# Hybrid dilated and neighbourhood attention encoder layer with adaptive normalisation and feed-forward

A Trainium2 kernel in Tile, and a series of changes to it. Each change is traced through the code, then its result is given.

For its main products the kernel splits each fp32 operand into a float32r high part and its remainder, and `product` accumulates three matmuls per contraction step in PSUM. Adaptive-norm modulation is built four columns per weight group `j`, partly before and during the value projections and partly in the branch loop, and the scales `am1` and `am2` come from it. Two attention branches run head by head from a slot table, with staging through DRAM scratch, and their gated results feed the output projection. The feed-forward products use a seven-product Strassen scheme: `a_operands` prepares weight sums and generators made by `up_products` are driven by `advance`. Tile pools with tags and `bufs` counts hold the buffers, Tile derives the waits, and `manual_schedule` blocks keep the named engines in code order.

## The inputs

The reference program's inputs, by name, type and shape:

~~~text
x: float32 [1, 1024, 1024]
c: float32 [1, 1024]
w_ada: float32 [1, 1024, 6144]
b_ada: float32 [1, 6144]
g_mix: float32 [1, 1024]
w_in: float32 [1, 1024, 5120]
rel_bias: float32 [32, 8]
na_rpb: float32 [1, 8, 15, 31]
w_branch_dil: float32 [1, 512, 1024]
w_branch_na: float32 [1, 512, 1024]
w_out: float32 [1, 1024, 1024]
g_ffn: float32 [1, 1024]
w_up: float32 [1, 1024, 5632]
conv_w: float32 [1, 3, 5632]
conv_b: float32 [1, 5632]
w_down: float32 [1, 2816, 1024]
g_final: float32 [1024]
~~~

## The kernel

This version passes the check below. Parts that the changes do not touch are left out, as marked.

~~~python
import collections
import contextlib
import math
import itertools
import numpy as np
import concourse.bass as bass
from concourse import mybir
FT = mybir.dt.float32
FR = mybir.dt.float32r
AF = mybir.ActivationFunctionType
OP = mybir.AluOpType
PSUM = bass.MemoryType.PSUM
DRAM = bass.MemoryType.DRAM
S = 1024
D = 1024
KT = 8
FF = 22
EPS = 1e-6
NEG = -1e30
BIG = 3.0e38
G = 3
NA_T0 = (0, 2, 6, 10)
NA_NC = (6, 8, 8, 6)
def hybrid_encoder(tc, xT, c, w_ada, small, w_in, p1_bias, p23_bias, na_bias, ln2_mult, ident, w_br, w_out,
# ... lines 25 to 27 left out
    const = tc.alloc_tile_pool(name="const", bufs=1)
    wpool = tc.alloc_tile_pool(name="w", bufs=2)
    dram = tc.alloc_tile_pool(name="scr", bufs=1, space=DRAM)
    def f(ap):
        return ap.bitcast(FT)
    idt = const.tile([128, 128], FT, name="idt")
    sm = const.tile([128, 248], FT, name="sm")
    cs = const.tile([128, KT], FT, name="cs")
    act.dma_start(cs, c)
    act.dma_start(idt, ident)
    ones = const.tile([128, 1], FT, name="ones")
    dve.memset(ones, 1.0)
    ada = const.tile([128, 48], FT, name="ada")
    am1 = const.tile([128, KT], FT, name="am1")
    am2 = const.tile([128, KT], FT, name="am2")
    b_ada, g_mix, g_ffn, g_fin = sm[:, 0:48], sm[:, 48:56], sm[:, 56:64], sm[:, 64:72]
    conv = sm[:, 72:248].rearrange("p (j m) -> p j m", j=4)
    def split(raw, hi, lo, lo_eng):
        act.activation(hi, raw, AF.Copy)
        n, cols = raw.shape[1], math.prod(raw.shape[1:])
        step = n // 2 if lo_eng is pool and cols > 512 and n % 2 == 0 else n
        for i in range(0, n, step):
            lo_eng.tensor_tensor(lo[:, i:i + step], raw[:, i:i + step], f(hi)[:, i:i + step], OP.subtract)
    def w_load(src):
        raw = wpool.tile([128, KT, 128], FT, name="wraw")
        sp.dma_start(raw, src)
        return raw
    def w_split(raw, lo_eng):
        hi = wpool.tile([128, KT, 128], FR, name="whi")
        lo = wpool.tile([128, KT, 128], FR, name="wlo")
        split(raw, hi, lo, lo_eng)
        return hi, lo
    ahead = {}
    def weights(t, lo_eng):
        return w_split(ahead.pop(t) if t in ahead else w_load(w_in[t]), lo_eng)
    def product(psum, w, moving, k0=0, n=KT, ks=None):
        whi, wlo = w
        for k in ks or range(n):
            mhi, mlo = moving(k)
            pe.matmul(psum, whi[:, k0 + k], mhi, start=k == 0, stop=False)
            pe.matmul(psum, whi[:, k0 + k], mlo, start=False, stop=False)
            pe.matmul(psum, wlo[:, k0 + k], mhi, start=False, stop=k == n - 1)
    halves = [slice(0, 512), slice(512, 1024)]
    hpool = tc.alloc_tile_pool(name="h", bufs=1, side="right")
    h = {}
    ps_g = tc.alloc_tile_pool(name="psg", bufs=2, space=PSUM)
    qkpool = tc.alloc_tile_pool(name="qk", bufs=4)
    def wide_sums(dst, blocks, col, first=False):
        for m in range(4):
            cc = slice(m * 128, m * 128 + 128)
            pe.matmul(dst[:, cc], blocks[:, cc], col.to_broadcast([128, 128]), start=first and m == 0, stop=False,
                      skip_group_check=True)
    def every(p):
        return p.rearrange("p (t c) -> p t c", c=128)[:, :, 0]
    def add_sums(pcol, sq, first, last, n=4):
        for t in range(n):
            pe.matmul(pcol[:, t:t + 1], sq[:, t * 128:(t + 1) * 128], ones, start=first and t == 0,
                      stop=last and t == n - 1, skip_group_check=True)
    def rstd_of(pcol, n):
        r = wpool.tile([128, KT], FT, name="rs", bufs=2)
        dve.tensor_scalar(r[:, :n], pcol[:, :n], 1.0 / D, EPS, OP.mult, OP.add)
        act.activation(r[:, :n], r[:, :n], AF.Sqrt)
        dve.reciprocal(r[:, :n], r[:, :n])
        return r
    def bcast(r, psum_pool, tag, n=4, bufs=1):
        pb = psum_pool.tile([128, 512], FT, name="pbc", tag=tag, bufs=bufs)
        for t in range(n):
            pe.transpose(pb[:, t * 128:(t + 1) * 128], r[:, t:t + 1].to_broadcast([128, 128]), idt)
        return pb
    def h_tile(dtype=FR):
        return hpool.tile([128, 512], dtype, name="h", bufs=32)
    early = tc.alloc_tile_pool(name="early", bufs=1, reuse_waits="tile")
    ones_m = early.tile([128, 128], FT, name="om")
    dve.memset(ones_m, 1.0)
    adapool = tc.alloc_tile_pool(name="ada", bufs=1, reuse_waits="tile")
    work = tc.alloc_tile_pool(name="start", bufs=2, side="right", reuse_waits="tile")
    ps_n = tc.alloc_tile_pool(name="psn", bufs=1, space=PSUM, reuse_waits="tile")
    ps_s = tc.alloc_tile_pool(name="psst", bufs=1, space=PSUM, reuse_waits="tile")
# ... lines 106 to 108 left out
    def wada_tile(j):
        p, name, bufs = next(homes if j < 4 else later)
        return p.tile([128, 2, 512], FT, name=name, bufs=bufs)
    def pair_load(j, i):
        wt = wada_tile(j)
        sp.dma_start(wt, w_ada[j][:, 2 * i:2 * i + 2])
        return [wt[:, t] for t in range(2)]
# ... lines 116 to 127 left out
    def ada_sums(parts, pa=None, stop=True, n=4, new=None):
        first = pa is None
        if first:
            pa = new if new is not None else ps_s.tile([128, 512], FT, name="pada", bufs=1)
        for i, (w, col) in enumerate(parts):
            for m in range(n):
                pe.matmul(pa[:, m:m + 1], w[:, m * 128:(m + 1) * 128], col, start=first and i + m == 0,
                          stop=stop and i == len(parts) - 1 and m == n - 1, skip_group_check=True)
        return pa
    def ada_bias(c0, pa, n=4):
        cc = slice(c0, c0 + n)
        dve.tensor_tensor(ada[:, cc], pa[:, :n], b_ada[:, cc], OP.add)
    def fold(dst, acc, tmp):
        dve.transpose(tmp, acc)
        blocks = tmp.rearrange("p (c i) -> p c i", i=32)
        for i, d in enumerate(dst):
            n = 16 // len(dst)
            dve.tensor_reduce(d, blocks[:, n * i:n * i + n], mybir.AxisListType.X, OP.add)
    def folds_in(tile, n):
        pick, sums = tile[:, 0:32], tile[:, 32:32 + 16 * n].rearrange("p (j x) -> p j x", j=n)
        dve.tensor_reduce(pick, idt.rearrange("p (b i) -> p i b", i=32), mybir.AxisListType.X, OP.add)
        return pick, sums
    spare = [ada[:, 32:48]], [am1, am2]
    def fold_bias(c0, n, pa, pick, sums):
        for q in range(4):
            pe.matmul(pa[32 * q:32 * q + 32, :4 * n], pick, sums.rearrange("p j (m q) -> p (j m) q", q=4)[:, :, q],
                      start=True, stop=True, skip_group_check=True)
        ada_bias(c0, pa, 4 * n)
    def ada_rows(wt, acc, ts, first, last):
        for t in ts:
            col, dst = cs[:, t:t + 1], wt[t] if t == last else acc
# ... lines 159 to 162 left out
    def x_load(hf):
        x = []
        for k in range(0, KT, 2):
            if hf == 0:
                x2k = qkpool.tile([128, 2, 512], FT, name=("ks", "qb")[k // 6], bufs=(4, 2)[k // 6])
# ... lines 168 to 174 left out
    def square(x, acc, ks, e):
        for k in ks:
            sq = early.tile([128, 512], FT, name="mt", bufs=3) if k else acc
            act.activation(sq, x[k], AF.Square)
            if k:
                e.tensor_tensor(acc, acc, sq, OP.add)
    def norm_bcast(pcol):
        return bcast(rstd_of(pcol, 4), ps_n, "pbc")
    def modulate(x, hf, ks, pb):
# ... lines 184 to 193 left out
    def scaled(x, k):
# ... lines 195 to 198 left out
        return lambda: dve.tensor_tensor(lo, t, f(hi), OP.subtract)
    def warm(n, dst, fresh=False):
        for _ in range(n):
            pe.matmul(dst, ones_m, ones_m, start=fresh, stop=False, skip_group_check=True)
    def v_load(br, hv):
        return [w_load(w_in[(8, 20)[br] + 2 * hv + t]) for t in range(2)]
    def v_tiles():
        return tuple(work.tile([128, 2, KT, 256], FR, name=n, bufs=1) for n in ("vwh", "vwl"))
# ... lines 207 to 212 left out
    vb_c = dram.tile([S, 512], FT, name="vbc")
    g_scr = dram.tile([16, 128, S], FT, name="gs")
    st_scr = dram.tile([4, 64, 128], FT, name="sts")
    f_scr = dram.tile([4, 2, 2, S], FT, name="fcs")
    o_scr = [dram.tile([4, 128, S], FT, name=n) for n in ("oa", "ob")]
    v_scr = dram.tile([S + 9 * 128, 512], FT, name="v")
    va_s, va_b = v_scr[:S], v_scr[S:].rearrange("(j p) n -> j p n", j=9)
    vb_s = [v_scr[64 * sum(NA_NC[:cb]):64 * sum(NA_NC[:cb + 1])] for cb in range(4)]
    def v_product(st, w, p=None, ks=range(KT), fresh=True):
        hi, lo = w
        p = ps_s.tile([128, 512], FT, name="pv", bufs=3)[:, :256] if p is None else p
# ... lines 224 to 230 left out
    def v_wide(*sts):
        ps = [ps_s.tile([128, 512], FT, name="pv", bufs=3) if len(sts) == 1 else ps_g.tile([128, 512], FT, name="pj")
# ... lines 233 to 241 left out
    def v_out(br, st, p, c0=0, queue=sp):
        vs = work.tile([128, 512], FT, name="vs", bufs=2)[:, :p.shape[-1]]
        act.activation(vs, p, AF.Copy)
        queue.dma_start((va_s, vb_c)[br][st * 128:st * 128 + 128, c0:c0 + p.shape[-1]], vs)
    sig = wpool.tile([128, KT], FT, name="rs", bufs=2)
# ... lines 247 to 252 left out
    def half_load(raws, tiles, i):
        for raw, t in zip(raws, tiles):
            sp.dma_start(raw[:, 4 * i:4 * i + 4], w_in[t][:, 4 * i:4 * i + 4])
    def qk_split(i, lo_eng):
        for raw, (hi, lo), e in zip(qk_raw, qk_w, lo_eng):
            split(raw[:, 4 * i:4 * i + 4], hi[:, 4 * i:4 * i + 4], lo[:, 4 * i:4 * i + 4], e)
# ... lines 259 to 275 left out
    def v_products(hv, sts, ks):
        for st in sts:
            v_product(st, v_w[hv], pvs[hv][st], ks, st % 2 == 0)
    def v_banks():
        banks = [ps_s.tile([128, 512], FT, name="pv", bufs=3) for _ in range(2)]
        return [banks[st // 2][:, st % 2 * 256:st % 2 * 256 + 256] for st in range(4)]
    def qk_tiles():
        return [[qkpool.tile([128, S], FR, name=n) for _ in range(2)] for n in ("qs", "ks", "kl")] + [[]]
    def at_once(ns, one, two=lambda: None):
        one()
        two()
# ... lines 287 to 295 left out
        def one():
            for da, db, pp in parts:
                act.activation(da, pp, AF.Copy)
        def two():
            for da, db, pp in parts:
                dve.tensor_tensor(db, pp, f(da), OP.subtract)
# ... lines 302 to 312 left out
        def one(heads=(0, 1)):
            for kh, ll, pp in [parts[i] for i in heads]:
                act.activation(kh, pp, AF.Copy, scale=0.125)
# ... lines 316 to 331 left out
    def q_blocks(qk, i):
        q = qkpool.tile([128, S], FR, name="qb", bufs=2)
# ... lines 334 to 359 left out
    with tc.manual_schedule(engines={e.engine for e in (sp, act, dve, pool, pe)}):
# ... lines 361 to 363 left out
        qk_raw = [wpool.tile([128, KT, 128], FT, name="wraw") for _ in range(2)]
        half_load(qk_raw, (0, 4), 0)
        v_raw = [qkpool.tile([128, KT, 128], FT, name="kl") for _ in range(2)]
# ... lines 367 to 373 left out
        v_raw1 = [qkpool.tile([128, KT, 128], FT, name=n) for n in ("kl", "qs")]
        for t, raw in enumerate(v_raw1):
            sp.dma_start(raw, w_in[10 + t])
        qk_w = [[wpool.tile([128, KT, 128], FR, name=n) for n in ("whi", "wlo")] for _ in range(2)]
        v_all = v_tiles()
        v_w = [[t[:, hv] for t in v_all] for hv in range(2)]
        qk_psum = [ps_g.tile([128, 512], FT, name="pj") for _ in range(2)]
        acc = ps_s.tile([128, 512], FT, name="pv", bufs=3)
# ... lines 382 to 386 left out
        rt = wpool.tile([128, KT], FT, name="rs", bufs=2)
        r, eps = rt[:, :4], rt[:, 4:5]
        dve.memset(eps, EPS)
        total = early.tile([128, 512], FT, name="sq", bufs=2)
        for k in range(KT):
            sq = early.tile([128, 512], FT, name="mt", bufs=3) if k else total
# ... lines 393 to 395 left out
        pcol = ps_n.tile([128, 512], FT, name="pcol")
        wide_sums(pcol, total, ones, True)
        pa = ps_s.tile([128, 512], FT, name="pada", bufs=1)
# ... lines 399 to 405 left out
        pbs = early.tile([128, 512], FT, name="mt", bufs=3)
# ... lines 407 to 412 left out
        for q in range(4):
            ks = range(2 * q, 2 * q + 2)
            piece_bias(q, pa if q > 1 else every(pa))
            if q == 0:
                stage = [ps_n.tile([128, 512], FT, name=n) for n in ("pcol", "pbc")]
# ... lines 418 to 436 left out
            if q == 2:
                sqa = early.tile([128, 512], FT, name="sq", bufs=2)
# ... lines 439 to 442 left out
            if q == 0:
                qk_products((0,), range(2))
                pa = ps_s.tile([128, 512], FT, name="pada", bufs=1)
# ... lines 446 to 467 left out
        pcol = ps_n.tile([128, KT], FT, name="pcol")
# ... lines 469 to 476 left out
        stage = [ps_n.tile([128, 512], FT, name="pcol"), ps_s.tile([128, 512], FT, name="pv", bufs=3)]
# ... lines 478 to 480 left out
        v_raws = [v_load(1, 0), [qkpool.tile([128, KT, 128], FT, name=n) for n in ("qs", "ks")]]
        for t, raw in enumerate(v_raws[1]):
            sp.dma_start(raw, w_in[22 + t])
        v_steps = [(0, 4, 5), (0, 6), (0, 7), None] + [(1, st) for st in range(8)]
        row_ends = (4, 7, 10, 12, 14, 17, 19, 22, 24, 24)
        sums = {}
        def row_pairs(n0, n1):
            while due:
                j = due.pop(0)
                dst = [folds[1][:, j - 4]] if j < 8 else spare[j - 8]
                fold(dst, sums.pop(j), early.tile([128, 512], FT, name="mt", bufs=3))
            for n in range(n0, n1):
                j, i = pairs[n]
                if i == 0:
                    sums[j] = early.tile([128, 512], FT, name="sq", bufs=2)
                for t, w in enumerate(rows.pop(n), 2 * i):
                    col = cs[:, t:t + 1]
                    if t == 0:
                        dve.tensor_scalar(sums[j], w, col, None, OP.mult)
                    else:
                        dve.scalar_tensor_tensor(sums[j], w, col, sums[j], OP.mult, OP.add)
                if i == 3:
                    due.append(j)
                if n + 7 < len(pairs):
                    rows[n + 7] = pair_load(*pairs[n + 7])
        def va_load(head, vr):
            cc = slice(64 * head, 64 * head + 64)
            sp.dma_start(vr[:, 0:8], va_s.rearrange("(t p) n -> p t n", p=128)[:, :, cc])
            sp.dma_start(vr[:, 8:15], va_b[1:8].rearrange("j p n -> p j n")[:, :, cc])
            for x_, j in ((0, 0), (64, 8)):
                sp.dma_start(vr[x_:x_ + 64, 15], va_b[j, 0:64, cc])
        def v_raw(load, head):
            vv = sm_pool.tile([128, 16, 128], FR, name="vv")
            load(head, f(vv[:, :, 64:128]))
            return vv
        def dil_loads(head):
            bt = sm_pool.tile([128, 896], FT, name="bias", bufs=2)
            sp.dma_start(bt[:, 0:512], p1_bias[head])
            sp.dma_start(bt[:, 512:896], p23_bias[head])
            return bt, v_raw(va_load, head)
        done_rows = 0
        folds = folds_in(early.tile([128, 512], FT, name="mt", bufs=3), 4)
        due = []
        for n, step in enumerate(v_steps[:10]):
            if step is None:
# ... lines 526 to 528 left out
                ps = [ps_g.tile([128, 512], FT, name="pj") for _ in range(2)]
# ... lines 530 to 538 left out
            else:
                p = v_wide(*step[1:])
            row_pairs(done_rows, row_ends[n])
            if step is not None:
                for st, pp in zip(step[1:], p):
                    v_out(step[0], st, pp, queue=act)
            done_rows = row_ends[n]
        act.activation(wpool.tile([128, KT], FT, name="rs", bufs=2), cs, AF.Exp)
        row_pairs(24, 24)
        fold_bias(16, 4, ps_s.tile([128, 512], FT, name="pada", bufs=1), *folds)
        adapool.release()
        early.release()
        sm_pool = tc.alloc_tile_pool(name="sm", bufs=2, reuse_waits="tile")
        lnm = sm_pool.tile([128, 384], FT, name="lnm", bufs=1)
# ... lines 553 to 571 left out
    ps_l = tc.alloc_tile_pool(name="psl", bufs=2, space=PSUM, reuse_waits="tile")
    ps_a = tc.alloc_tile_pool(name="psa", bufs=2, space=PSUM, reuse_waits="tile")
    def finish_o(po, dst):
        act.activation(dst, po[64:128], AF.Copy)
        dve.tensor_tensor(dst, po[0:64], dst, OP.add)
# ... lines 577 to 582 left out
    def window(t, t0, n=1):
        if t0 is None:
            return t.rearrange("p (r x t) -> p x r t", r=4, x=16)[:, 0:16:15]
        return t.rearrange("p (r t) -> p r t", r=4)[:, :, t0:t0 + 32 * n].rearrange("p r (c t) -> p c r t", c=n)
    def softmax(d, bias, pp, mi, li):
        dve.tensor_tensor_reduce(pp, d, bias, -1.0, BIG, OP.add, OP.min, mi)
        act.activation(pp, pp, AF.Exp, bias=mi, scale=-1.0, accum_out=li)
    gspool = tc.alloc_tile_pool(name="gs", bufs=2, side="right", reuse_waits="tile")
    at_pool = tc.alloc_tile_pool(name="at", bufs=2, reuse_waits="tile")
    def split_t(pt, m=128, n=512):
        th, tl = (at_pool.tile([128, 512], FR, name=x_, bufs=3) for x_ in ("th", "tl"))
# ... lines 594 to 596 left out
    side, second, count, credit = collections.deque(), collections.deque(), [0, 0], [0]
    def aside(ns, one=lambda: None, two=lambda: None):
        side.append((ns, one, two))
        count[0] += 1
        return count[0]
    def flush():
        while second:
            second.popleft()()
            count[1] += 1
    def emit():
        ns, one, two = side.popleft()
        one()
        second.append(two)
        return ns
# ... lines 611 to 620 left out
    def finish(po, dst):
        o_marks.append(aside(600, lambda: act.activation(dst, po[64:128], AF.Copy),
                             lambda: dve.tensor_tensor(dst, po[0:64], dst, OP.add)))
    o_marks, o_count = [], [0]
    def o_tile():
# ... lines 626 to 628 left out
        return ps_a.tile([128, 512], FT, name="O")
# ... lines 630 to 632 left out
            def one(i=i):
                act.activation(hi[:, i:i + n], raw[:, i:i + n], AF.Copy)
                pool.tensor_tensor(lo[:, i:i + n], raw[:, i:i + n], f(hi)[:, i:i + n], OP.subtract)
            mark = aside(600, one)
        return mark
    slots = collections.defaultdict(lambda: {"first": [], "O": [], "T": [], "late O": [], "S": [], "last": [], "W": []})
    def at(slot, phase, job, *args):
        slots[slot][phase].append((job, args))
    class DilHead:
        def __init__(self, pair, pr, i, s0, u, st):
            self.pair = pair
            self.pr, self.i, self.u, self.st, self.head = pr, i, u, st, 2 * pr + i
# ... lines 645 to 662 left out
        def load(self):
            loads[self.head] = dil_loads(self.head)
# ... lines 665 to 670 left out
        def far_scores(self, r):
# ... lines 672 to 674 left out
            s = ps_l.tile([128, 512], FT, name="S")
            P = self.P[r] = sm_pool.tile([128, 2, 256], FT, name="P", bufs=5)
# ... lines 677 to 686 left out
        def far_turn(self, r):
            P = self.P.pop(r)
            pt = ps_a.tile([128, 512], FT, name="T")
# ... lines 690 to 706 left out
        def near_scores(self, n):
# ... lines 708 to 710 left out
            s = ps_l.tile([128, 512], FT, name="S")
            P = sm_pool.tile([128, 2, 256], FT, name="P", bufs=5)
# ... lines 713 to 726 left out
        def near_turn(self, js):
            pt = ps_a.tile([128, 512], FT, name="T")
# ... lines 729 to 756 left out
    class DilPair:
        def __init__(self, pr):
            self.pr, s0 = pr, 16 * pr
            at(s0, "first", self.begin) if pr else self.begin()
            for i in range(2):
                DilHead(self, pr, i, s0 + 8 * i, lambda: self.u, lambda: self.st)
            at(s0 + 17, "T", self.turn)
            at(s0 + 20, "last", self.factors)
            at(s0 + 21, "last", self.shares)
            for n, g, z in ((25, 1, 0), (26, 1, 1), (29, 0, 0), (30, 0, 1)):
                at(s0 + n, "last", self.weigh, g, z)
            at(s0 + 31, "first", self.merge)
        def begin(self):
            self.u = [at_pool.tile([128, S], FT, name=n) for n in ("u1", "u23")]
            self.st = sm_pool.tile([128, 4, 2, 8], FT, name="st")
        def turn(self):
            pt = ps_a.tile([128, 512], FT, name="T")
            pe.transpose(pt[:64, :128], self.st.rearrange("p s i b -> p (s i b)"), idt)
            return lambda: self.rows(pt)
        def rows(self, pt):
            rows = at_pool.tile([64, 128], FT, name="fs", bufs=1)
            dve.tensor_copy(rows, pt[:64, :128])
            sp.dma_start(st_scr[self.pr], rows)
            self.fs = at_pool.tile([64, 4, 32], FT, name="fs", bufs=1)
# ... lines 781 to 785 left out
        def factors(self):
            fs = self.fs
            self.fa = fa = at_pool.tile([64, 2, 32], FT, name="fa", bufs=1)
            self.fl = fl = at_pool.tile([64, 32], FT, name="fl", bufs=1)
# ... lines 790 to 810 left out
        def load(self, g, z):
            fb = self.fb[g, z] = at_pool.tile([128, 512], FT, name="fb")
            sp.dma_start(fb, f_scr[self.pr, g][:, 512 * z:512 * z + 512].rearrange("i (o n) -> i o n", o=1)
                         .to_broadcast([2, 64, 512]))
        def weigh(self, g, z):
            ensure(self.done)
            dst = self.u[g][:, 512 * z:512 * z + 512]
# ... lines 818 to 828 left out
    class NaHead:
        def __init__(self, head, s0):
            self.head, self.i = head, head % 2
            self.a = slice(64 * self.i, 64 * self.i + 64)
# ... lines 833 to 844 left out
        def load(self):
            if self.i == 0:
                oTs[self.head // 2] = at_pool.tile([128, S], FT, name=("u1", "u23")[self.head // 2 % 2])
            self.st = at_pool.tile([128, 2, 8], FT, name="stb")
            self.vv = v_raw(vb_load, self.head)
        def prepare(self):
            for part in ((96, slice(0, 4)), (128, slice(4, 12)), (96, slice(12, 16))):
                self.mark = aside(500, lambda part=part: v_tile(self.vv, (part,)))
        def bias(self, cb):
            kn = 48 * NA_NC[cb]
            bt = self.bt[cb] = sm_pool.tile([128, 896], FT, name="bias", bufs=2)
            sp.dma_start(bt[:, :2 * kn], na_bias[self.head][:, na_col[cb]:na_col[cb] + 2 * kn])
        def scores(self, cb):
# ... lines 858 to 863 left out
            P = self.P[cb] = sm_pool.tile([128, 2, 384], FT, name="P", bufs=5)
            for R in range(2):
                s = ps_l.tile([128, 512], FT, name="S")
# ... lines 867 to 882 left out
        def turn(self, pair, y):
# ... lines 884 to 887 left out
            pt = ps_a.tile([128, 512], FT, name="T")
# ... lines 889 to 907 left out
            def one():
                for dst, pv in parts:
                    act.activation(dst, pv[64:128], AF.Copy)
# ... lines 911 to 916 left out
    def fill_steps():
# ... lines 918 to 927 left out
        for n, (t, kind, to) in enumerate(jobs):
            ensure(w_mark)
            if n + 1 < len(jobs):
                w_next = [wpool.tile([128, KT, 128], FR, name=x_) for x_ in ("whi", "wlo")]
# ... lines 932 to 936 left out
            for hf in range(2):
                ensure(marks[-2])
                p = ps_g.tile([128, 512], FT, name="pj")
                for k in range(KT):
                    q_step(int(kind == "q" and to > 3), p, w, hf, k)
                    if k == KT - 1:
                        if kind == "g":
                            def out(p=p, to=to, hf=hf):
                                g = gspool.tile([128, 512], FT, name="gs")
# ... lines 946 to 967 left out
    def run(jobs):
        return [job(*args) for job, args in jobs]
# ... lines 970 to 997 left out
    opool = tc.alloc_tile_pool(name="o", bufs=1, reuse_waits="tile")
    o = [[opool.tile([128, 4, S], FR, name=f"o0{n}") for n in ("hi", "lo")]]
    work = tc.alloc_tile_pool(name="gate", bufs=1, reuse_waits="tile")
    o.append([work.tile([128, 4, S], FR, name=f"o1{n}") for n in ("hi", "lo")])
    g2 = g_scr.rearrange("(b m) p s -> m p b s", b=2)
    gates, ws, w_raw = {}, {}, {}
    def gate_load(i):
        gates[i] = work.tile([128, 2, 512], FT, name="g", bufs=3)
        sp.dma_start(gates[i], g2[i // 2][:, :, halves[i % 2]])
    def o_split(br, pr, hf):
        hi, lo = (t[:, pr, halves[hf]] for t in o[br])
        raw = opool.tile([128, 512], FT, name="oraw", bufs=6)
# ... lines 1010 to 1012 left out
    def gate_start():
        for i in range(2):
            gate_load(i)
        act.activation(gates[0], gates[0], AF.Sigmoid)
    def first_split():
        ws[0] = w_split(w_raw[0], pool)
# ... lines 1019 to 1022 left out
    def opener(job, *args):
        two = []
        aside(500, lambda: two.append(job(*args)), lambda: two[0] and two[0]())
# ... lines 1026 to 1038 left out
    ps = tc.alloc_tile_pool(name="ps", bufs=1, space=PSUM, reuse_waits="tile")
    for name in ("pcol", "pbc"):
        ps.tile([128, 512], FT, name=name)
    mxpool = tc.alloc_tile_pool(name="mx", bufs=1, side="right", reuse_waits="tile")
    def half_tile(dtype=FT):
        return mxpool.tile([128, 512], dtype, name="x2", bufs=16)
    def load_x(src, hf, m):
        x = half_tile()
        sp.dma_start(x, src[m][:, halves[hf]])
        return x
    x2 = [[], []]
    mpool = tc.alloc_tile_pool(name="mg", bufs=1, side="right", reuse_waits="tile")
    ms = [mpool.tile([128, KT, S], FR, name=n) for n in ("mhi", "mlo")]
# ... lines 1052 to 1055 left out
    def row_load(n):
        j, t = late[n]
        rows[n] = opool.tile([128, 512], FT, name="oraw", bufs=6)
        sp.dma_start(rows[n], w_ada[j][:, t])
    def row_add(n):
        j, t = late[n]
        w, col = rows.pop(n), cs[:, t:t + 1]
        if t == 0:
            sums[j] = ps.tile([128, 512], FT, name="pcol")
            dve.tensor_scalar(sums[j], w, col, None, OP.mult)
        else:
            dst = w if t == KT - 1 else sums[j]
            dve.scalar_tensor_tensor(dst, w, col, sums[j], OP.mult, OP.add)
            sums[j] = dst
        if t == KT - 1:
            held = [d for x in spare for d in x] if j == 10 else []
            n = 3 if held else 1
            folds = folds_in(opool.tile([128, 512], FT, name="oraw", bufs=6), n)
            to = folds[1].rearrange("p j x -> p (j x)")
            for c, d in zip((0, 16, 24), held):
                act.activation(to[:, c:c + d.shape[1]], d, AF.Copy)
            fold([folds[1][:, n - 1]], dst, opool.tile([128, 512], FT, name="oraw", bufs=6))
            def then():
                fold_bias(4 * (j + 1 - n), n, ps.tile([128, 512], FT, name="pbc"), *folds)
                if n > 1:
                    dve.scalar_tensor_tensor(am2, ada[:, 32:40], 1.0, g_ffn, OP.add, OP.mult)
            return then
        return lambda: None
    row_load(0)
    for i in range(2 * KT):
        m, hf = divmod(i, 2)
        cols = halves[hf]
        if hf == 0 and m + 2 < KT:
            w_raw[m + 2] = w_load(w_br[m + 2])
# ... lines 1090 to 1101 left out
        then = row_add(i)
        p = []
        for br in range(2):
            p.append(ps.tile([128, 512], FT, name="pj", bufs=6))
            product(p[br], ws[m], lambda k: [t[:, k, cols] for t in o[br]], 4 * br, 4)
        then()
        g = gates.pop(i)
        dve.tensor_tensor(g[:, 0], p[0], g[:, 0], OP.mult)
        dve.tensor_tensor(p[1], p[1], g[:, 1], OP.mult)
# ... lines 1111 to 1116 left out
    def operand(t, hi, lo, lo_eng):
        act.activation(hi, t, AF.Copy)
        lo_eng.tensor_tensor(lo, t, f(hi), OP.subtract)
    STEPS = (("11", "B11"), ("S2", "T2"), ("S1", "T1"), ("S3", "T3"), ("12", "B21"), ("S4", "B22"), ("22", "T4"))
    names = tuple(b for _, b in STEPS)
    def a_operands(raw, n, work, st, lo_eng=pool, last=False, w_at=0, spot=None, apart=False, s4_at=0):
        spot = spot or big
        a11, a12, a21, a22 = raw[0][:, 0], raw[0][:, 1], raw[1][:, 0], raw[1][:, 1]
        ws = spot([128, 2, n, 128])
        S2, S1 = ws[:, 0], ws[:, 1]
        S4 = S1 if apart else a12
        def pair(src, names, hi, lo, eng=pool):
            split(src, hi, lo, eng)
            for i, name in enumerate(names):
                st[name] = (hi[:, i], lo[:, i])
        pool.tensor_tensor(S1, a21, a22, OP.add)
        pool.tensor_tensor(S2, S1, a11, OP.subtract)
        pool.tensor_tensor(a21, a11, a21, OP.subtract)
        def outer(at):
            if w_at == at:
                hi, lo = (wpool.tile([128, KT, 128], FR, name=t).rearrange("p (a b) m -> p a b m", a=2)[:, :, :n]
                          for t in ("whi", "wlo"))
                pair(raw[0], ("11", "12"), hi, lo, lo_eng)
        def s_tiles():
            pools = [work(t) for t in ("wsh", "wsl")]
            return [p.tile([128, 2, 4, 128], FR, name=t, bufs=b)[:, :, :n] for (p, b), t in zip(pools, ("wsh", "wsl"))]
        outer(0)
        yield
        if s4_at == 2:
            pool.tensor_tensor(S4, a12, S2, OP.subtract)
        pair(ws, ("S2", "S1"), *s_tiles())
        if w_at != 3 and not s4_at:
            dve.tensor_tensor(S4, a12, S2, OP.subtract)
        yield
        if s4_at == 3:
            pool.tensor_tensor(S4, a12, S2, OP.subtract)
        pair(raw[1], ("S3", "22"), *s_tiles())
        yield
        outer(3)
        if w_at == 3:
            dve.tensor_tensor(S4, a12, S2, OP.subtract)
        if last:
            p, b = work("wsl")
            s4 = p.tile([128, 2, 4, 128], FR, name="wsl", bufs=b)[:, :, :n]
        else:
            s4 = spot([128, 2, n, 128], FR)
        pair((ws if apart else raw[0])[:, 1:2], ("S4",), s4[:, 0:1], s4[:, 1:2])
        yield
    def products(st, n, moving, done, seq=range(7), in_psum=False, hold=None, spare=None):
        p, c = {}, {}
        def bank(x_):
            p[x_] = ps.tile([128, 512], FT, name="pj", bufs=6)
            return p[x_]
        def tmp(x_):
            c[x_] = hold[0] if hold and x_ == "t" else wide()
            return c[x_]
# ... lines 1173 to 1207 left out
    def reserve(tile_pool, tags):
        for name, size, bufs in tags:
            tile_pool.tile([128, size // 4], FT, name=name, bufs=bufs)
    keep = tc.alloc_tile_pool(name="keep", bufs=1, reuse_waits="tile")
    reserve(keep, (("wc", 2048, 5), ("big", 4096, 9)))
    def wide(dtype=FT):
        return keep.tile([128, 512], dtype, name="wc", bufs=5)
    def big(shape, dtype=FT):
        return keep.tile(shape, dtype, name="big", bufs=9)
# ... lines 1217 to 1219 left out
    def moved(n, k, src, then=None, direct=None, home=None):
        hi, lo = home or op_home(n, k)
        copy = src
        if direct is None:
            copy = ps.tile([128, 512], FT, name="stage", tag=next(stages))
# ... lines 1225 to 1230 left out
    def a_load(i):
        ra = big([128, S])
        sp.dma_start(ra, a_scr[i])
        return ra
    def b_operands(g0, mov):
# ... lines 1236 to 1244 left out
        for n, src in (("B11", 0), ("T2", 1), ("T1", None), ("T3", 0), ("B21", 2), ("B22", 3), ("T4", 2)):
            mov[n] = []
            for k in range(G):
                b11, t2, b21, b22 = b[k]
                def then(copy):
                    if n == "T2":
                        dve.tensor_tensor(b11, copy, b11, OP.subtract)
                    if n == "B21":
                        dve.tensor_tensor(b21, copy, t2, OP.subtract)
# ... lines 1254 to 1268 left out
    def acc(m, hf, src):
        xx = x3[m, hf]
        dve.scalar_tensor_tensor(xx, src, ada[:, 40 + m:41 + m], xx, OP.mult, OP.add)
    jobs = [(g0, q) for g0 in range(0, 9, G) for q in range(4)]
    def down_load(g0, q):
        raw = []
        for i in range(2):
            if i == 0 and q % 2:
                r = work.tile([128, 2, G, 128], FT, name="xr", bufs=1)
            else:
                r = wpool.tile([128, KT, 128], FT, name="wraw").rearrange("p (a b) m -> p a b m", a=2)[:, :, :G]
# ... lines 1280 to 1282 left out
    oppool = tc.alloc_tile_pool(name="ops", bufs=1, reuse_waits="tile")
    op_pools = {n: (oppool, 8) for n in ("B11", "B21", "T4")}
    def op_home(n, k):
        p, bufs = op_pools[n] if (n, k) != ("T4", 2) else (up1, 1)
        t = p.tile([128, 2, 512], FR, name="op", bufs=bufs)
        return t[:, 0], t[:, 1]
    ops = {n: [op_home(n, k) for k in range(4)] for n in ("B11", "B21")}
    x_scr = dram.tile([KT, 128, S], FT, name="xs")
    a_scr = dram.tile([FF, 128, S], FT, name="as")
# ... lines 1292 to 1294 left out
    def shifted(src, b, hi, lo):
        act.activation(hi, src, AF.Identity, bias=b)
        dve.scalar_tensor_tensor(lo, src, b, f(hi), OP.add, OP.subtract)
    def out_tile(hf, m, sqa, scaled):
        cols = halves[hf]
        w = out_w.pop()
        if hf + m < KT:
            out_w.append(w_split(w_load(w_out[(m + 1) % KT]), pool))
        p = ps.tile([128, 512], FT, name="pj", bufs=6)
        product(p, w, lambda k: [t[:, k, cols] for t in ms])
        xx = x2[hf][m]
        dve.scalar_tensor_tensor(xx, p, ada[:, 16 + m:17 + m], xx, OP.mult, OP.add)
        sp.dma_start(x_scr[m][:, cols], xx)
        sq = sqa if m == 0 else wide()
        if m == KT - 1:
            dve.tensor_tensor(sq, xx, xx, OP.mult)
        else:
            act.activation(sq, xx, AF.Square)
        act.activation(scaled, xx, AF.Copy, scale=am2[:, m:m + 1])
        if 0 < m < KT - 1 or m and hf == 0:
            (dve if hf and m > 2 or m == KT - 1 else pool).tensor_tensor(sqa, sqa, sq, OP.add)
        return sq
    def up_load(t):
        raw = []
        for i in range(2):
            r = big([128, KT, 128]) if t in (0,) or t > 1 and t % 2 else wpool.tile([128, KT, 128], FT, name="wraw")
            sp.dma_start(r, w_up[t + FF * i])
            raw.append(r.rearrange("p (a b) m -> p a b m", a=2))
        return raw
    raw = [big([128, 2, 512]) for _ in range(4)]
    m1 = [raw[k // 2][:, k % 2] for k in range(KT)]
    sqa = wide()
    out_w = [ws.pop(KT)]
    for m in range(KT):
        out_tile(0, m, sqa, m1[m])
    pcol = ps.tile([128, 512], FT, name="pcol")
    add_sums(pcol, sqa, True, True)
    bc = bcast(rstd_of(pcol, 4), ps, "pbc")
    for k in range(KT):
        dve.tensor_tensor(m1[k], m1[k], bc, OP.mult)
        shifted(m1[k], shift2[:, k:k + 1], *ops[("B11", "B21")[k // 4]][k % 4])
    m2 = []
    sqa = wide()
    sts = [{} for _ in range(FF)]
    up1 = tc.alloc_tile_pool(name="up1", bufs=2, reuse_waits="tile")
    reserve(up1, (("wsh", 4096, 2), ("wsl", 4096, 2), ("op", 4096, 1)))
    s_homes = {n: itertools.cycle([(up1, 2)] * 2 + [None]) for n in ("wsh", "wsl")}
    def s_home(n):
        return next(s_homes[n]) or (up2[0], 1)
# ... lines 1344 to 1367 left out
    oppool2 = tc.alloc_tile_pool(name="ops2", bufs=1, side="right", reuse_waits="tile")
# ... lines 1369 to 1372 left out
    work = tc.alloc_tile_pool(name="up", bufs=2, reuse_waits="tile")
# ... lines 1374 to 1376 left out
    def extra(shape, dtype=FT):
        return work.tile(shape, dtype, name="xb", bufs=2)
    def conv_in(y, t, hf, src):
        act.activation(y[:, halves[hf]], src, AF.Identity, bias=conv[:, 3, t:t + 1], scale=conv[:, 1, t:t + 1])
    def conv_taps(y, t, ph):
        w0, w2 = conv[:, 0, t:t + 1], conv[:, 2, t:t + 1]
        def tap(dst, src, wt):
            dve.scalar_tensor_tensor(y[:, dst], src, wt, y[:, dst], OP.mult, OP.add)
# ... lines 1385 to 1390 left out
    def up_products(t, st, seq=range(7)):
# ... lines 1392 to 1416 left out
        def store():
            sp.dma_start(a_scr[t], ys[0])
        return products(st, 4, lambda n, k: late[n][k] if n in late else ops[n][k], done,
                        seq, hold=held if t == 2 else None,
                        spare=None if t == FF - 1 else
                        lambda: ps.tile([128, 512], FT, name="stage", tag=next(stages)))
# ... lines 1423 to 1426 left out
    gens = [up_products(t, sts[t], (0, 4, 1, 2, 3, 5, 6)) for t in range(3)]
    def advance(g):
        for j in g:
            if j >= 0:
                return j
    pcol = ps.tile([128, 512], FT, name="pcol")
# ... lines 1433 to 1444 left out
    def t_split(n, k, src, b):
        shifted(src, b, *ops[n][k])
    with tc.manual_schedule(engines={act.engine, dve.engine, pool.engine}):
        def scale(k):
            dve.tensor_tensor(m2[k], m2[k], bc, OP.mult)
        def t2_sum(k):
            dve.tensor_tensor(t2[k], m2[k], m1[k], OP.add)
        def t2_split(k):
            t_split("T2", k, t2[k], shift2[:, 4 + k:5 + k])
        def t1_sum(k):
            dve.tensor_tensor(m1[k], m2[4 + k], t2[k], OP.subtract)
        def t1_split(k):
            operand(m1[k], *ops["T1"][k], dve)
# ... lines 1458 to 1475 left out
        t1_split(0)
        scale(6)
        t1_split(1)
        t1_sum(2)
        t1_sum(3)
        t1_split(2)
# ... lines 1482 to 1484 left out
        next(prep[1])
        for k in range(4):
            late["B22"].append((half_tile(FR), half_tile(FR)))
            shifted(m2[4 + k], shift2[:, 4 + k:5 + k], *late["B22"][k])
        late["T4"] = [(half_tile(FR), half_tile(FR)) for _ in range(4)]
        for k in range(5):
            if k < 4:
                dve.tensor_tensor(m1[4 + k], m1[4 + k], t2[k], OP.subtract)
                act.activation(late["T4"][k][0], m1[4 + k], AF.Copy)
            if k > 0:
                hi, lo = late["T4"][k - 1]
                dve.tensor_tensor(lo, m1[3 + k], f(hi), OP.subtract)
    def both():
        for g in gens[:2]:
            advance(g)
    both()
    raw[2] = up_load(2)
    both()
    both()
    next(prep[1])
    raw[3] = up_load(3)
    nxt = a_operands(raw.pop(2), 4, s_home, sts[2], w_at=None, spot=extra)
    next(nxt)
    both()
    next(nxt)
    both()
# ... lines 1511 to 1538 left out
    def x3_load(q):
        for m, hf in ((q + 4, 1), (q, 0), (q, 1), (q + 4, 0)):
            x3[m, hf] = load_x(x_scr, hf, m)
# ... lines 1542 to 1565 left out
    def end_weights(m):
        raw = wpool.tile([128, KT, 128], FT, name="wraw")
        sp.dma_start(raw[:, :4].rearrange("p (a b) m -> p a b m", a=2),
                     w_down[m].rearrange("p (a b) m -> p a b m", a=2)[:, :, 9:11])
        w = big([128, 2, 4, 128], FR)
        split(raw[:, :4], w[:, 0], w[:, 1], dve)
        return w[:, 0], w[:, 1]
    def end_norm(hf, cs, bc, m):
        xx = x3[m, hf][:, cs]
        dve.scalar_tensor_tensor(xx, xx, g_fin[:, m:m + 1], bc, OP.mult, OP.mult)
        sp.dma_start(out[m][:, halves[hf]][:, cs], xx)
    eps = am1[:, 5:6]
    pool.memset(eps, EPS)
    end_w = {m: end_weights(m) for m in range(2)}
    before = None
    with tc.manual_schedule(engines={dve.engine}):
        for hf, cs in ((0, slice(0, 512)), (1, slice(0, 256)), (1, slice(256, 512))):
            n = cs.stop - cs.start
            late = []
            for m in range(KT):
                if hf == 0 and m + 2 < KT:
                    end_w[m + 2] = end_weights(m + 2)
                p = ps.tile([128, 512], FT, name="pj", bufs=6)[:, :n]
                product(p, end_w[m], lambda i: [t[:, cs] for t in ends[hf, i]], n=4)
                xx = x3[m, hf][:, cs]
                dve.scalar_tensor_tensor(xx, p, ada[:, 40 + m:41 + m], xx, OP.mult, OP.add)
                if before and 1 <= m < (5 if cs.start else KT):
                    end_norm(*before, m - 1)
                sq = wide()[:, :n]
                act.activation(sq, xx, AF.Square)
                if m == 0:
                    sqa = sq
                elif m < (7 if cs.start == 0 else 5):
                    pool.tensor_tensor(sqa, sqa, sq, OP.add)
                else:
                    late.append(sq)
            if before:
                for m in range(4 if cs.start else KT - 1, KT):
                    end_norm(*before, m)
            pcol = ps.tile([128, 512], FT, name="pcol")
            late.insert(0, sqa)
            for i, sq in enumerate(late):
                add_sums(pcol, sq, i == 0, i == len(late) - 1, n // 128)
            r = wpool.tile([128, KT], FT, name="rs", bufs=2)[:, :n // 128]
            act.activation(r, pcol[:, :n // 128], AF.Sqrt, bias=eps, scale=1.0 / D)
            dve.reciprocal(r, r)
            before = hf, cs, bcast(r, ps, "pbc", n // 128)[:, :n]
        bc2 = bcast(r, ps, "pj", 2, 6)[:, :n]
        hf, cs, bc = before
        xs = {m: x3[m, hf][:, cs] for m in range(KT)}
        bs = wide()[:, :n]
        for m in (4, 5):
            act.activation(xs[m], xs[m], AF.Copy, scale=g_fin[:, m:m + 1])
        act.activation(bs, bc2, AF.Copy)
        ys = {m: wide().rearrange("p (t s) -> p t s", t=2) for m in (4, 0, 2, 6)}
        for i in range(2):
            pool.tensor_tensor(ys[4][:, i], xs[4 + i], bs, OP.mult)
        dst = out[:, :, halves[hf]][:, :, cs]
        for m in (0, 1, 2, 3, 6, 7):
            dve.scalar_tensor_tensor(ys[m // 2 * 2][:, m % 2], xs[m], g_fin[:, m:m + 1], bc, OP.mult, OP.mult)
            if m % 2:
                sp.dma_start(dst[m - 1:m + 1].rearrange("t p s -> p t s"), ys[m - 1])
            if m == 6:
                act.dma_start(dst[4:6].rearrange("t p s -> p t s"), ys[4])
    for p in (oppool2, mxpool, work, up1, oppool, keep, ps, dram, wpool, const):
        p.release()
_POS = np.array([4 * t + r for r in range(4) for t in range(256)])
# ... lines 1633 to 1642 left out
    def window(u0, u1):
        r, u = np.divmod(np.arange(4 * (u1 - u0)), u1 - u0)
        rel = 4 * (u0 + u - 16 - p % 32) + r - p // 32
        return np.where(np.abs(rel) <= 64, _bucket(rel), 32)
# ... lines 1647 to 1667 left out
def _rows(w):
    k, n = w.shape[0] // 128, w.shape[1] // 128
    return w.reshape(k, 128, n, 128).transpose(2, 1, 0, 3)
def _cols(v):
    return v.reshape(-1, 128).T
def _layout(x, c, w_ada, b_ada, g_mix, w_in, rel_bias, na_rpb, w_branch_dil, w_branch_na, w_out, g_ffn, w_up, conv_w,
            conv_b, w_down, g_final):
    neg = np.full((8, 1), NEG, np.float32)
# ... lines 1676 to 1698 left out
def kernel(**inputs):
# ... lines 1700 to 1705 left out
    args = {k: nc.dram_tensor(k, v.shape, mybir.dt.from_np(v.dtype), kind="ExternalInput").ap()
            for k, v in arrays.items()}
    out = nc.dram_tensor("out", (KT, 128, S), FT, kind="ExternalOutput").ap()
# ... lines 1709 to 1716 left out
~~~

## The check

Each version is built for the chip and then run in the instruction-level simulator with its race detector on. The run must end, and the outputs must be finite and agree with the reference within bounds. A version can fail by a data race (a PSUM bank conflict among them), a semaphore race, a deadlock, NaN or inf, wrong values, a read of memory that it has not written, or a refusal by the build. The simulator fills memory that was never written with NaN and refuses most reads of bytes that still belong to an earlier tile. Tile gives a tile its slot at its first write; tiles of one tag take their slots in the order in which the code first writes them, while other ready work may be reordered; a deadlock over slots is found when the kernel is built.

## Change 1, to the kernel above

~~~diff
--- before.py
+++ after.py
@@ -763,8 +763,8 @@
             at(s0 + 17, "T", self.turn)
             at(s0 + 20, "last", self.factors)
             at(s0 + 21, "last", self.shares)
-            for n, g, z in ((25, 1, 0), (26, 1, 1), (29, 0, 0), (30, 0, 1)):
-                at(s0 + n, "last", self.weigh, g, z)
+            for n, (g, z) in enumerate(((1, 0), (1, 1), (0, 0), (0, 1))):
+                at(s0 + 24 + 2 * n, "last", self.weigh, g, z)
             at(s0 + 31, "first", self.merge)
         def begin(self):
             self.u = [at_pool.tile([128, S], FT, name=n) for n in ("u1", "u23")]
@@ -1067,20 +1067,6 @@
             dst = w if t == KT - 1 else sums[j]
             dve.scalar_tensor_tensor(dst, w, col, sums[j], OP.mult, OP.add)
             sums[j] = dst
-        if t == KT - 1:
-            held = [d for x in spare for d in x] if j == 10 else []
-            n = 3 if held else 1
-            folds = folds_in(opool.tile([128, 512], FT, name="oraw", bufs=6), n)
-            to = folds[1].rearrange("p j x -> p (j x)")
-            for c, d in zip((0, 16, 24), held):
-                act.activation(to[:, c:c + d.shape[1]], d, AF.Copy)
-            fold([folds[1][:, n - 1]], dst, opool.tile([128, 512], FT, name="oraw", bufs=6))
-            def then():
-                fold_bias(4 * (j + 1 - n), n, ps.tile([128, 512], FT, name="pbc"), *folds)
-                if n > 1:
-                    dve.scalar_tensor_tensor(am2, ada[:, 32:40], 1.0, g_ffn, OP.add, OP.mult)
-            return then
-        return lambda: None
     row_load(0)
     for i in range(2 * KT):
         m, hf = divmod(i, 2)
@@ -1099,12 +1085,14 @@
             ws[m + 1] = w_split(w_raw[m + 1], pool)
         if i + 1 < 2 * KT:
             row_load(i + 1)
-        then = row_add(i)
+        row_add(i)
         p = []
         for br in range(2):
             p.append(ps.tile([128, 512], FT, name="pj", bufs=6))
             product(p[br], ws[m], lambda k: [t[:, k, cols] for t in o[br]], 4 * br, 4)
-        then()
+        if i % 8 == 7:
+            j = late[i][0]
+            ada_bias(4 * j, ada_sums([(sums.pop(j), ones)], new=ps.tile([128, 512], FT, name="pbc")))
         g = gates.pop(i)
         dve.tensor_tensor(g[:, 0], p[0], g[:, 0], OP.mult)
         dve.tensor_tensor(p[1], p[1], g[:, 1], OP.mult)
@@ -1478,29 +1466,40 @@
         t1_split(1)
         t1_sum(2)
         t1_sum(3)
+        advance(gens[0])
         t1_split(2)
         t1_split(3)
         for k in range(4):
             t_split("T3", k, m2[k], dshift[:, k:k + 1])
+            if k == 1:
+                advance(gens[1])
+        advance(gens[0])
         next(prep[1])
         for k in range(4):
             late["B22"].append((half_tile(FR), half_tile(FR)))
             shifted(m2[4 + k], shift2[:, 4 + k:5 + k], *late["B22"][k])
         late["T4"] = [(half_tile(FR), half_tile(FR)) for _ in range(4)]
-        for k in range(5):
-            if k < 4:
-                dve.tensor_tensor(m1[4 + k], m1[4 + k], t2[k], OP.subtract)
-                act.activation(late["T4"][k][0], m1[4 + k], AF.Copy)
-            if k > 0:
-                hi, lo = late["T4"][k - 1]
-                dve.tensor_tensor(lo, m1[3 + k], f(hi), OP.subtract)
+        def t4_high(k):
+            dve.tensor_tensor(m1[4 + k], m1[4 + k], t2[k], OP.subtract)
+            act.activation(late["T4"][k][0], m1[4 + k], AF.Copy)
+        def t4_low(k):
+            hi, lo = late["T4"][k]
+            dve.tensor_tensor(lo, m1[4 + k], f(hi), OP.subtract)
+        t4_high(2)
+        advance(gens[1])
+        advance(gens[0])
+        t4_high(0)
+        t4_high(1)
+        t4_low(0)
+        t4_low(1)
+        t4_low(2)
+        t4_high(3)
+        advance(gens[1])
+        t4_low(3)
     def both():
         for g in gens[:2]:
             advance(g)
-    both()
     raw[2] = up_load(2)
-    both()
-    both()
     next(prep[1])
     raw[3] = up_load(3)
     nxt = a_operands(raw.pop(2), 4, s_home, sts[2], w_at=None, spot=extra)
~~~

The change respaces the `weigh` slots, replaces `row_add`'s closing fold with `ada_sums` and `ada_bias` per `j`, and interleaves `advance` calls with the operand preparation. Two things are to be checked: whether each `weigh` finds its `fb` tile loaded at its new slot, and whether `ada[:, 32:40]` and `am2` still receive their final values before `out_tile` uses `am2`.

`weigh` is registered at `s0 + 24`, 26, 28 and 30 in place of 25, 26, 29 and 30. The `(g, z)` pairs keep their order and all stand before `merge` at `s0 + 31`. `fb` is filled by the `sp.dma_start` in `load`, and the order from that write to its reader is a tile dependency. The respaced reads thus wait for their loads.

In `row_pairs`, `fold` for `j == 8` fills `ada[:, 32:48]`, and for `j == 9` it fills `am1` and `am2`. These are parked partial sums: each covers the 32 partitions of one quadrant and has no bias. The removed lines copied them as `held`, ran `fold_bias` over three groups into `ada[:, 32:44]`, and formed `am2` from `ada[:, 32:40]` and `g_ffn`.

The new `ada_bias(4 * j, ...)` runs only at `i == 7` and `i == 15`, four columns each, so `ada[:, 32:40]` keeps partial sums. `am2` keeps them too, and `out_tile` multiplies by `scale=am2[:, m:m + 1]`. Every byte is written and finite, so the run ends with a wrongly scaled feed-forward input.

Verdict: it gives wrong values.

Result: the version gave wrong values.

~~~text
output 0 (1, 1024, 1024): relative error 9.838e-01 (under 2e-2 is asked for); farthest at (0, 864, 127): -3.520132541656494 for -84.90587615966797
~~~

## Change 2, to the kernel above

~~~diff
--- before.py
+++ after.py
@@ -1589,44 +1589,35 @@
                 product(p, end_w[m], lambda i: [t[:, cs] for t in ends[hf, i]], n=4)
                 xx = x3[m, hf][:, cs]
                 dve.scalar_tensor_tensor(xx, p, ada[:, 40 + m:41 + m], xx, OP.mult, OP.add)
-                if before and 1 <= m < (5 if cs.start else KT):
+                if before and m >= 1:
                     end_norm(*before, m - 1)
                 sq = wide()[:, :n]
                 act.activation(sq, xx, AF.Square)
                 if m == 0:
                     sqa = sq
-                elif m < (7 if cs.start == 0 else 5):
+                elif m < 6:
                     pool.tensor_tensor(sqa, sqa, sq, OP.add)
                 else:
                     late.append(sq)
             if before:
-                for m in range(4 if cs.start else KT - 1, KT):
+                for m in range(KT - 1, KT):
                     end_norm(*before, m)
             pcol = ps.tile([128, 512], FT, name="pcol")
             late.insert(0, sqa)
             for i, sq in enumerate(late):
                 add_sums(pcol, sq, i == 0, i == len(late) - 1, n // 128)
-            r = wpool.tile([128, KT], FT, name="rs", bufs=2)[:, :n // 128]
-            act.activation(r, pcol[:, :n // 128], AF.Sqrt, bias=eps, scale=1.0 / D)
-            dve.reciprocal(r, r)
-            before = hf, cs, bcast(r, ps, "pbc", n // 128)[:, :n]
-        bc2 = bcast(r, ps, "pj", 2, 6)[:, :n]
+            before = hf, cs, bcast(rstd_of(pcol, n // 128), ps, "pbc", n // 128)[:, :n]
         hf, cs, bc = before
-        xs = {m: x3[m, hf][:, cs] for m in range(KT)}
-        bs = wide()[:, :n]
-        for m in (4, 5):
-            act.activation(xs[m], xs[m], AF.Copy, scale=g_fin[:, m:m + 1])
-        act.activation(bs, bc2, AF.Copy)
-        ys = {m: wide().rearrange("p (t s) -> p t s", t=2) for m in (4, 0, 2, 6)}
-        for i in range(2):
-            pool.tensor_tensor(ys[4][:, i], xs[4 + i], bs, OP.mult)
-        dst = out[:, :, halves[hf]][:, :, cs]
-        for m in (0, 1, 2, 3, 6, 7):
-            dve.scalar_tensor_tensor(ys[m // 2 * 2][:, m % 2], xs[m], g_fin[:, m:m + 1], bc, OP.mult, OP.mult)
-            if m % 2:
-                sp.dma_start(dst[m - 1:m + 1].rearrange("t p s -> p t s"), ys[m - 1])
-            if m == 6:
-                act.dma_start(dst[4:6].rearrange("t p s -> p t s"), ys[4])
+        y = {m: wide().rearrange("p (t s) -> p t s", t=2) for m in range(0, KT, 2)}
+        for m in range(KT):
+            yy, xx = y[m // 2 * 2][:, m % 2], x3[m, hf][:, cs]
+            if m < 8:
+                dve.scalar_tensor_tensor(yy, xx, g_fin[:, m:m + 1], bc, OP.mult, OP.mult)
+            else:
+                act.activation(xx, xx, AF.Copy, scale=g_fin[:, m:m + 1])
+                pool.tensor_tensor(yy, xx, bc, OP.mult)
+        for m in (0,2,4,6):
+            (act if m == 2 else sp).dma_start(out[m:m + 2, :, halves[hf]][:, :, cs].rearrange("t p s -> p t s"), y[m])
     for p in (oppool2, mxpool, work, up1, oppool, keep, ps, dram, wpool, const):
         p.release()
 _POS = np.array([4 * t + r for r in range(4) for t in range(256)])
~~~

The change computes the final norm's factor with `rstd_of`, gives two squares per pass to `late`, and writes the last columns through four `y` tiles stored at the end. Two things are to be checked: whether the five `wc` slots suffice for `sqa`, the `late` squares and the `y` tiles, and whether no GpSimd instruction that reads `bc` in PSUM is emitted.

`reserve` and `wide` give tag `wc` five slots. In each pass the `m == 0` square is `sqa`. Squares 1 to 5 are free once `pool.tensor_tensor` has added them, and squares 6 and 7 go to `late`, so `add_sums` counts all eight once and three tiles are held until its matmuls. The four `y` tiles are first written by instructions that read `bc`, which depends through `rstd_of` on those same matmuls. No `add_sums` needs a `y`, and four tiles fit in five slots. The previous `bc` is read for `m - 1` = 0 to 6 in the loop and for 7 after it, ahead of the next `bcast`.

`KT` is 8, so `if m < 8` is true for every `m` in `range(KT)` and the `pool.tensor_tensor(yy, xx, bc, OP.mult)` under `else` is never emitted. The page "PSUM — Partial Sum Buffer" of the Trainium skill allows VectorE one PSUM tensor input: here that is `bc`, while `xx` is in SBUF and `g_fin` is a per-partition scalar. The four stores take two planes each, so all eight are written.

Verdict: it passes the check.

Result: the version passed the check.

## Change 3, to the kernel above

This one passes the check and is taken as given; later changes start from it.

~~~diff
--- before.py
+++ after.py
@@ -1478,29 +1478,40 @@
         t1_split(1)
         t1_sum(2)
         t1_sum(3)
+        advance(gens[0])
         t1_split(2)
         t1_split(3)
         for k in range(4):
             t_split("T3", k, m2[k], dshift[:, k:k + 1])
+            if k == 1:
+                advance(gens[1])
+        advance(gens[0])
         next(prep[1])
         for k in range(4):
             late["B22"].append((half_tile(FR), half_tile(FR)))
             shifted(m2[4 + k], shift2[:, 4 + k:5 + k], *late["B22"][k])
         late["T4"] = [(half_tile(FR), half_tile(FR)) for _ in range(4)]
-        for k in range(5):
-            if k < 4:
-                dve.tensor_tensor(m1[4 + k], m1[4 + k], t2[k], OP.subtract)
-                act.activation(late["T4"][k][0], m1[4 + k], AF.Copy)
-            if k > 0:
-                hi, lo = late["T4"][k - 1]
-                dve.tensor_tensor(lo, m1[3 + k], f(hi), OP.subtract)
+        def t4_high(k):
+            dve.tensor_tensor(m1[4 + k], m1[4 + k], t2[k], OP.subtract)
+            act.activation(late["T4"][k][0], m1[4 + k], AF.Copy)
+        def t4_low(k):
+            hi, lo = late["T4"][k]
+            dve.tensor_tensor(lo, m1[4 + k], f(hi), OP.subtract)
+        t4_high(2)
+        advance(gens[1])
+        advance(gens[0])
+        t4_high(0)
+        t4_high(1)
+        t4_low(0)
+        t4_low(1)
+        t4_low(2)
+        t4_high(3)
+        advance(gens[1])
+        t4_low(3)
     def both():
         for g in gens[:2]:
             advance(g)
-    both()
     raw[2] = up_load(2)
-    both()
-    both()
     next(prep[1])
     raw[3] = up_load(3)
     nxt = a_operands(raw.pop(2), 4, s_home, sts[2], w_at=None, spot=extra)
~~~

## Change 4, on top of change 3

~~~diff
--- before.py
+++ after.py
@@ -485,10 +485,6 @@
         row_ends = (4, 7, 10, 12, 14, 17, 19, 22, 24, 24)
         sums = {}
         def row_pairs(n0, n1):
-            while due:
-                j = due.pop(0)
-                dst = [folds[1][:, j - 4]] if j < 8 else spare[j - 8]
-                fold(dst, sums.pop(j), early.tile([128, 512], FT, name="mt", bufs=3))
             for n in range(n0, n1):
                 j, i = pairs[n]
                 if i == 0:
@@ -499,8 +495,6 @@
                         dve.tensor_scalar(sums[j], w, col, None, OP.mult)
                     else:
                         dve.scalar_tensor_tensor(sums[j], w, col, sums[j], OP.mult, OP.add)
-                if i == 3:
-                    due.append(j)
                 if n + 7 < len(pairs):
                     rows[n + 7] = pair_load(*pairs[n + 7])
         def va_load(head, vr):
@@ -519,8 +513,7 @@
             sp.dma_start(bt[:, 512:896], p23_bias[head])
             return bt, v_raw(va_load, head)
         done_rows = 0
-        folds = folds_in(early.tile([128, 512], FT, name="mt", bufs=3), 4)
-        due = []
+        due = {}
         for n, step in enumerate(v_steps[:10]):
             if step is None:
                 for ks in (slice(0, 4), slice(4, 8)):
@@ -542,10 +535,14 @@
             if step is not None:
                 for st, pp in zip(step[1:], p):
                     v_out(step[0], st, pp, queue=act)
+            for j in due.pop(n, ()):
+                ada_bias(4 * j, ada_sums([(sums.pop(j), ones)]))
+            due[n + 2] = [j for j in range(4, 10) if done_rows < 4 * j - 12 <= row_ends[n]]
             done_rows = row_ends[n]
         act.activation(wpool.tile([128, KT], FT, name="rs", bufs=2), cs, AF.Exp)
-        row_pairs(24, 24)
-        fold_bias(16, 4, ps_s.tile([128, 512], FT, name="pada", bufs=1), *folds)
+        for j in sum(due.values(), []):
+            ada_bias(4 * j, ada_sums([(sums.pop(j), ones)]))
+        dve.scalar_tensor_tensor(am2, ada[:, 32:40], 1.0, g_ffn, OP.add, OP.mult)
         adapool.release()
         early.release()
         sm_pool = tc.alloc_tile_pool(name="sm", bufs=2, reuse_waits="tile")
@@ -1082,6 +1079,7 @@
             return then
         return lambda: None
     row_load(0)
+    later_sums = None
     for i in range(2 * KT):
         m, hf = divmod(i, 2)
         cols = halves[hf]
@@ -1104,7 +1102,11 @@
         for br in range(2):
             p.append(ps.tile([128, 512], FT, name="pj", bufs=6))
             product(p[br], ws[m], lambda k: [t[:, k, cols] for t in o[br]], 4 * br, 4)
-        then()
+        if i % 8 == 0 and i:
+            later_sums()
+        later_sums = then if i % 8 == 7 else later_sums
+        if i == 15:
+            later_sums()
         g = gates.pop(i)
         dve.tensor_tensor(g[:, 0], p[0], g[:, 0], OP.mult)
         dve.tensor_tensor(p[1], p[1], g[:, 1], OP.mult)
~~~

The change replaces `row_pairs`' folds with `ada_sums` and `ada_bias` issued two steps later, computes `am2` there, and defers `then()` in the branch loop. Two things are to be checked: whether the two `sq` slots can serve every `sums[j]` until its `ada_sums`, and whether `ada[:, 32:48]`, `am1` and `am2` hold what `row_add` expects of `held` at `j == 10`.

`sums[j]` uses tag `sq` of `early`, `bufs=2`, and its rows end at `4 * j - 12`. By `row_ends`, groups 4 to 9 finish in steps 0, 2, 3, 5, 7 and 8, and `ada_sums` reads them in steps 2, 4, 5, 7, 9 and after the loop. `sums[6]` is first written in step 2 and waits for the matmuls on `sums[4]`, issued in that step. Those need finished sums and the `pada` bank, no later VectorE instruction. The pairs 7 and 5, 8 and 6, 9 and 7 behave alike, so two slots suffice.

`ada_bias` writes four columns per group, so groups 4 to 9 fill `ada[:, 16:40]`. `row_add` is untouched: at `j == 10` and `t == KT - 1` its first `act.activation` copies `spare`'s `ada[:, 32:48]`. The removed `fold` for `j == 8` wrote all sixteen of those columns. Now 40:44 are first written by the `fold_bias` inside `then`, which runs after this copy, so the copy reads unwritten columns of `ada`.

A second fault lies behind it: `fold_bias` would take finished values for quadrant sums and spoil `ada[:, 32:40]` and `am2`, on a chip too. The copy is met first.

Verdict: it reads memory that it has not written, or goes out of bounds.

Result: the version read memory that it had not written, or went out of bounds.

~~~text
RuntimeError: Attempt to read data for sbuf tensor ada_70 (id: 10) accessed memory that's partially uninitialized
~~~
